# A change to a kernel

A Trainium2 kernel in Tile. Each change is traced through the code before it is run; then its result is given, and at the end why.

## The inputs

From the reference program:

~~~python
D_MODEL = 1024
BATCH = 1
SEQ = 1024
DEPTH = 1
DEC_BATCH = 1
DEC_SEQ = 1024
PAST_LEN = 128
D_MIX = D_MODEL
MLA_HEADS = 4
NOPE_DIM = 128
ROPE_DIM = 64
V_DIM = 128
QK_DIM = NOPE_DIM + ROPE_DIM
Q_LORA = 256
KV_LORA = 128
ROPE_THETA = 10000.0
Q_BLOCK = 128
MLA_WIDTH = MLA_HEADS * V_DIM
FOURIER_WIDTH = D_MIX - MLA_WIDTH
F_GROUPS = 8
F_GROUP_DIM = FOURIER_WIDTH // F_GROUPS
D_IN = Q_LORA + KV_LORA + ROPE_DIM + FOURIER_WIDTH
D_FF = int(math.ceil(8 * D_MODEL / 3 / 256) * 256)
N_MOD = 6
EPS = 1e-6
kernel_name = "hybrid_mla_fnet_adaln_encoder"
_drawn_inputs = setup_inputs
def setup_inputs(seed: int = 0) -> dict:
    key = jax.random.key(seed)
    ks = jax.random.split(key, 24)
    f32 = jnp.float32
    def nrm(k, shape, fan_in, mult=1.0):
        return jax.random.normal(k, shape, f32) * (mult * fan_in ** -0.5)
    def gain(k, shape):
        return 1.0 + 0.05 * jax.random.normal(k, shape, f32)
    return {
        "x_prompt": jax.random.normal(ks[0], (BATCH, SEQ, D_MODEL), f32),
        "x_sample": jax.random.normal(ks[1], (DEC_BATCH, DEC_SEQ, D_MODEL), f32),
        "c_prompt": jax.random.normal(ks[2], (BATCH, D_MODEL), f32),
        "c_sample": jax.random.normal(ks[3], (DEC_BATCH, D_MODEL), f32),
        "w_ada": nrm(ks[4], (DEPTH, D_MODEL, N_MOD * D_MODEL), D_MODEL, 0.5),
        "b_ada": 0.02 * jax.random.normal(ks[5], (DEPTH, N_MOD * D_MODEL), f32),
        "g_mix": gain(ks[6], (DEPTH, D_MODEL)),
        "w_in": nrm(ks[7], (DEPTH, D_MODEL, D_IN), D_MODEL),
        "g_q_lat": gain(ks[8], (DEPTH, Q_LORA)),
        "w_uq": nrm(ks[9], (DEPTH, Q_LORA, MLA_HEADS * QK_DIM), Q_LORA),
        "g_kv_lat": gain(ks[10], (DEPTH, KV_LORA)),
        "w_ukv": nrm(ks[11], (DEPTH, KV_LORA, MLA_HEADS * (NOPE_DIM + V_DIM)), KV_LORA),
        "w_four": nrm(ks[12], (DEPTH, F_GROUPS, F_GROUP_DIM, F_GROUP_DIM), F_GROUP_DIM),
        "w_out": nrm(ks[13], (DEPTH, D_MIX, D_MODEL), D_MIX),
        "g_ffn": gain(ks[14], (DEPTH, D_MODEL)),
        "w_gate": nrm(ks[15], (DEPTH, D_MODEL, D_FF), D_MODEL),
        "w_up": nrm(ks[16], (DEPTH, D_MODEL, D_FF), D_MODEL),
        "w_down": nrm(ks[17], (DEPTH, D_FF, D_MODEL), D_FF),
        "g_final": gain(ks[18], (D_MODEL,)),
    }
def setup_inputs(seed=0):
    import zlib
    import numpy as np
    out = dict(_drawn_inputs(seed))
    spreads = {}
    factors = {'b_ada': 2.799,
     'g_mix': 6.41,
     'g_q_lat': 8.0,
     'w_uq': 3.144,
     'g_kv_lat': 8.0,
     'g_ffn': 3.898}
    for name, (base, spread) in spreads.items():
        noise = np.random.default_rng([zlib.crc32(name.encode()), seed]).standard_normal(out[name].shape)
        drawn = base * np.exp(spread * noise) if base else spread * noise
        out[name] = __import__('jax').numpy.asarray(drawn.astype(out[name].dtype))
    for name, factor in factors.items():
        out[name] = (out[name] * factor).astype(out[name].dtype)
    return out
~~~

## The kernel

This version passes the check below. Parts that the changes do not touch are left out, as marked.

~~~python
import functools
import math
from contextlib import ExitStack
import numpy as np
import concourse.bass as bass
import concourse.tile as tile
from concourse import mybir
from concourse.masks import make_identity
from concourse._compat import with_exitstack
F32 = mybir.dt.float32
F32R = mybir.dt.float32r
BF16 = mybir.dt.bfloat16
# ... lines 13 to 17 left out
P = 128
D = 1024
N = 1024
NC = D // P
# ... lines 22 to 32 left out
FF = 2816
NF = FF // P
# ... lines 35 to 47 left out
def hybrid_encoder_kernel(ctx: ExitStack, tc: tile.TileContext, a: dict):
# ... lines 49 to 52 left out
    def split(hi, lo, src, eng=None):
        here["a"] = nc.scalar.copy(hi, src).ins
        here["v"] = (eng or nc.vector).tensor_tensor(out=lo, in0=src, in1=rd(hi), op=ALU.subtract).ins
    def first(early, late):
# ... lines 57 to 63 left out
    def mm3(out, lh, ll, rh, rl, first, last, cont=False):
        nc.tensor.matmul(out, lh, rh, start=first, stop=False, skip_group_check=cont)
        nc.tensor.matmul(out, lh, rl, start=False, stop=False, skip_group_check=cont)
        here["t"] = nc.tensor.matmul(out, ll, rh, start=False, stop=last, skip_group_check=cont).ins
# ... lines 68 to 101 left out
    wo_d = dram.tile([P, 4, D], F32, name="wo_d")
    wm_d = [dram.tile([P, 4, D], F32, name=f"wm_d{s}") for s in range(2)]
    wn_d = dram.tile([NY2, D], F32, name="wn_d")
# ... lines 105 to 107 left out
    fo_d = [dram.tile([N, D], F32, name=f"fo_d{s}") for s in range(2)]
    x2_d = [dram.tile([N, D], F32, name=f"x2_d{s}") for s in range(2)]
    s_d = [dram.tile([7, NF // 2, P, 512], F32, name=f"s_d{s}") for s in range(2)]
    t_d = dram.tile([4, NF // 2, P, 512], F32, name="t_d")
# ... lines 112 to 140 left out
    with ExitStack() as st:
# ... lines 142 to 144 left out
        pp = st.enter_context(tc.tile_pool(name="p1_ps", bufs=8, space=PSUM, reuse_waits="tile"))
        def bank():
            return pp.tile([P, 512], F32, tag="b", name="bank")
        def xtile():
            return w2.tile([P, D], F32, tag="x", name="xt", bufs=4)
# ... lines 150 to 199 left out
        def fold_q(wukT):
            for h in range(HEADS):
                ps = bank().rearrange("p (a b) -> p a b", a=4)
                for c in range(2):
                    nc.tensor.matmul(ps[:, c, :], wuqT[:, h, c * P : (c + 1) * P], wukT[:, h, :], start=True, stop=True)
                    nc.vector.scalar_tensor_tensor(
                        out=wq[:, c, h * P : (h + 1) * P], in0=ps[:, c, :], scalar=gq[:, c : c + 1], in1=gkvr,
# ... lines 207 to 211 left out
        def fold_out(h, wo2, wuvT, outs):
            for g in range(2):
                gs = slice(512 * g, 512 * g + 512)
                ps = bank()
                nc.tensor.matmul(ps, wuvT[:, h, :], wo2[:, h % 2, gs], start=True, stop=True)
                nc.vector.tensor_scalar(out=outs[g], in0=ps, scalar1=gq[:, 2:3], scalar2=None, op0=ALU.mult)
# ... lines 218 to 231 left out
        def extras():
            cols1 = [(2 * D, D), (5 * D, D)]
# ... lines 234 to 256 left out
            for g in range(2):
# ... lines 258 to 262 left out
                for c in range(4):
                    k, i = c // 2, c % 2
                    ps = bank()
                    for q in range(2):
                        with tc.issue_after(here["t"]):
                            nc.tensor.matmul(ps[64 * q : 64 * q + 64, :], lw[:, 2 * i + q, 64 * k : 64 * k + 64], wo4[i][:, q, gs],
                                             start=True, stop=True)
                    for s in range(2):
                        so = stile("so")
                        nc.vector.tensor_tensor(out=so, in0=ps, in1=ga[s], op=ALU.mult)
# ... lines 273 to 284 left out
        def wz_split(i, t):
            for b in range(0, 4, 2):
                split(wz_h[:, i + b : i + b + 2, :], wz_l[:, i + b : i + b + 2, :], t[:, b : b + 2, :])
        def prep_wcs(i, wf):
            ps = bank().rearrange("p (a b) -> p a b", a=4)
            for p in range(4):
                nc.tensor.matmul(ps[:, p, :], wf[:, p, (i % 2) * P : (i % 2 + 1) * P], c2, start=True, stop=True)
            for v, sl in ((ps[:, :, 0:64], slice(0, NCOS)), (ps[:, :, 64:128], slice(NZC, NCS))):
# ... lines 293 to 296 left out
            v = ps[:, :, 64:128:32].unsqueeze(1).broadcast_to([P, 3, 4, 2])
# ... lines 298 to 314 left out
        def squares(k, ms):
            for u in range(2):
                jk = w.tile([P, D], BF16, tag="junk", name="junk", bufs=1)
# ... lines 318 to 343 left out
        def flip(k, g):
# ... lines 345 to 363 left out
            if k == 0:
                gs = slice(2 * g, 2 * g + 2)
                split(st1["hh", k][:, gs], st1["hl", k][:, gs], hf[:, gs])
        def evenodd(k, root=None):
# ... lines 368 to 371 left out
            for i, op in enumerate((ALU.add, ALU.subtract)):
# ... lines 373 to 383 left out
                for g in range(2):
                    gs = slice(4 * g, 4 * g + 4)
                    split(fh[:, gs], fl[:, gs], f[:, gs])
# ... lines 387 to 424 left out
        def z_square(pz, mz):
            jk = w.tile([P, D], BF16, tag="junk", name="junk", bufs=1)
# ... lines 427 to 429 left out
        def z_out(k, u, pz, sk, rz):
# ... lines 431 to 446 left out
            split(kv[:, 0, :], kv[:, 1, :], sk[:, QL : QL + KVL])
# ... lines 448 to 454 left out
        def latents(k, u):
# ... lines 456 to 468 left out
            split(both[:, 0], both[:, 1], pl)
# ... lines 470 to 515 left out
        wo2 = [wo_load(0, wide("hf", (P, 2, D)))]
# ... lines 517 to 531 left out
        wo2.append(wo_load(1, wide("hl1", (P, 2, D))))
# ... lines 533 to 614 left out
        def pair(k):
# ... lines 616 to 623 left out
            def prepare(kk):
                scale_t(kk)
                st1["steps"] = evenodd(kk)
                next(st1["steps"])
            def between(c):
# ... lines 629 to 634 left out
                else:
                    if k + 1 < nk:
                        next(st1["steps"], None)
                        next(st1["steps"], None)
# ... lines 639 to 642 left out
            if k + 1 < nk:
                with tc.issue_after(here["zc"]):
                    next(st1["steps"], None)
# ... lines 646 to 661 left out
        def raw_tile(name):
            return wr.tile([P, NT], F32, tag="raw", name=name, bufs=8)
        for _ in range(8):
            raw_tile("raw")
# ... lines 666 to 670 left out
        def table_load(k):
            for c in range(2):
                raws[k, c] = raw_tile("raw")
                nc.sync.dma_start(raws[k, c][:, : (NT, 512)[k]], a[("tcos", "tsin")[k]][:, c, :])
        table_load(0)
        cor = raw_tile("raw")
        nc.sync.dma_start(cor[:, :NTE], a["tcor"])
        def zcos_split(s, eng=None):
            z = [wr.tile([P, 4, NCOS], F32R, tag=f"z{i}", name=f"zh{i}", bufs=1) for i in range(2)]
            for c in range(0, 4, 2):
                split(z[0][:, c : c + 2], z[1][:, c : c + 2], zc[s][:, c : c + 2, :NCOS], eng)
            return z
        def nyq_split():
            for s in range(2):
                ss = slice(NNYQ * s, NNYQ * s + NNYQ)
                split(zn[0][:, :, ss], zn[1][:, :, ss], zc[s][:, :, NCOS:])
# ... lines 687 to 690 left out
        def wm_loads(s, g, h):
            raw = [raw_tile("wraw")[:, :512] for _ in range(2)]
            for c in range(2):
                here["wraw"] = nc.sync.dma_start(raw[c], wm_d[s][:, 2 * h + c, 512 * g : 512 * g + 512]).ins
            return raw
        def wm_half(s, g, h, pool, raw=None):
# ... lines 697 to 701 left out
            raw = wm_loads(s, g, h) if raw is None else raw
            for c in range(2):
                if h == 0:
                    split(wm[0][:, c, :], wm[1][:, c, :], raw[c])
                else:
                    nc.scalar.activation(wm[0][:, c, :], raw[c], AF.Copy, scale=cmask[:, 6:7])
                    nc.vector.scalar_tensor_tensor(out=wm[1][:, c, :], in0=raw[c], scalar=cmask[:, 6:7],
# ... lines 709 to 713 left out
        split(zxs[0], zxs[1], zx)
        z0 = zcos_split(0)
        for c in range(2):
            split(tb[0][0][:, c, :], tb[0][1][:, c, :], raws[0, c])
# ... lines 718 to 731 left out
    S = {}
# ... lines 733 to 749 left out
        S[s] = (lat, ckv)
# ... lines 751 to 782 left out
    def absorb_q(s, b, h, bankf):
# ... lines 784 to 789 left out
        split(qa[0], qa[1], pq[:, :256])
        S["qa", s, b, h] = qa
    def stage3_loads():
        for tag, n, bufs in (("qp", 512, 4), ("hv", 512, 2), ("sk", 512, 2), ("gah", 512, 1), ("qa0", 256, 3), ("qa1", 256, 3),
                             ("ckv0", 1024, 1), ("ckv1", 1024, 1), ("ql0", 512, 2), ("ql1", 512, 2), ("rc", 512, 1), ("rs", 512, 1)):
# ... lines 795 to 801 left out
        for i in range(2):
            last = nc.sync.dma_start(rd(ql[i]), lat_d[0][:, i, 0:2, 0:256]).ins
        def then(out, in_):
            nonlocal last
            with tc.issue_after(last):
                last = nc.sync.dma_start(out, in_).ins
        then(rc, a["ropec"])
        then(rs, a["ropes"])
        S["ld"] = last
# ... lines 811 to 816 left out
    with ExitStack() as st:
# ... lines 818 to 820 left out
        pp = st.enter_context(tc.tile_pool(name="p2_ps", bufs=1, space=PSUM, reuse_waits="tile"))
# ... lines 822 to 828 left out
        for tag, n, bufs in (("wm010", 2, 1), ("wm110", 2, 1), ("wn1", 1, 1), ("A0", 2, 1), ("A1", 2, 1), ("B0", 2, 1), ("B1", 2, 1),
                             ("wnh", 1, 1), ("wn0", 1, 1), ("wm001", 2, 1), ("wm101", 2, 1)):
# ... lines 831 to 840 left out
        def zsplit(s, zcos=None):
# ... lines 842 to 844 left out
            with behind() if s == 0 else ExitStack():
                for c in range(0, 4, 2):
                    split(zsin[0][:, c : c + 2], zsin[1][:, c : c + 2], zs[s][:, c : c + 2, :])
            zh[s] = (zcos, zsin)
        def dft(s, mid=None):
            z = zh.pop(s)
            A = [w.tile([P, 2, 512], F32R, tag=f"A{i}", name=f"A{i}", bufs=1) for i in range(2)]
            last = [w.tile([P, 2, 2], F32R, tag=f"An{i}", name=f"An{i}", bufs=1) for i in range(2)]
            B = [w.tile([P, 2, 512], F32R, tag=f"B{i}", name=f"B{i}", bufs=1) for i in range(2)]
# ... lines 854 to 856 left out
            for q in (0, 2, 1) if s == 0 else (0, 1):
# ... lines 858 to 873 left out
                else:
                    parts = [(A[i][:, q, :], last[i][:, q, :]) for i in range(2)]
                split(parts[0][0][:, :256], parts[1][0][:, :256], pe[:m, :256])
                split(parts[0][0][:, 256:], parts[1][0][:, 256:], po[:m, :256])
                split(parts[0][1], parts[1][1], pe[:m, 256:NTE])
# ... lines 879 to 889 left out
            for q in range(2):
# ... lines 891 to 897 left out
                split(B[0][:, q, :], B[1][:, q, :], pb)
            return A, B, nyt, last
# ... lines 900 to 912 left out
        def prep_wm(s, gs, ready=None):
            wms.setdefault(s, {})
            for g in gs:
                wnr, raw = ready or prep_loads(s, g)
                wn = wn1 if ready else prep_wn(s, g, wnr)
                with ExitStack() as st:
# ... lines 919 to 921 left out
                    halves = [wm_half(s, g, h, w, raw[h]) for h in range(2)]
                    wms[s][g] = halves, list(wn)[-1]
        def fourier_out(s, ABn, j, g):
            A, B, ny, last = ABn
            (wc, wd), wn = wms[s][g]
# ... lines 927 to 929 left out
            for q in range(2):
                mm3(pa, A[0][:, q, js], A[1][:, q, js], wc[0][:, q, :], wc[1][:, q, :], q == 0, False)
# ... lines 932 to 939 left out
            if j == 0:
                pn = bank2()
                for q in range(2):
                    mm3(pn[:2, :], last[0][:, q, :], last[1][:, q, :], wc[0][:, q, :], wc[1][:, q, :], q == 0, False)
# ... lines 944 to 949 left out
        with behind():
            for c in range(2):
                split(tb[1][0][:, c, :], tb[1][1][:, c, :], raws[1, c][:, :512])
# ... lines 953 to 962 left out
        def mod2(c):
            if c + 3 < NC:
                mod2_load(c + 3)
            if c == 0:
                chunks["ps"] = bank2("d")
            wt = chunks.pop(c)
            for j in range(4):
                nc.tensor.matmul(chunks["ps"][32 * j : 32 * j + 32, :], scT[:, c, :], wt[:, j, :],
                                 start=(c == 0), stop=(c == NC - 1))
        def mod2_load(c):
            chunks[c] = wa.tile([P, 4, 512], F32, tag="wada2", name="wada2", bufs=4)
            nc.sync.dma_start(chunks[c], a["w_ada"][c * P : (c + 1) * P, 3 * D : 3 * D + 2048].rearrange("p (j n) -> p j n", n=512))
# ... lines 975 to 983 left out
        for s in range(2):
            for t in range(8):
# ... lines 986 to 1011 left out
                if s == 0:
# ... lines 1013 to 1019 left out
                    if t in (4, 6):
                        c = t // 2 - 2
                        with behind():
                            split(wq_h[:, c, :], wq_l[:, c, :], rd(wq_l[:, c, :]))
            if s == 0:
                mr = wa.tile([P, 512], F32, name="modrow2")
                def last_mod():
                    mod2(NC - 2)
                    mod2(NC - 1)
                    here["mr"] = nc.vector.tensor_copy(mr, chunks.pop("ps")).ins
# ... lines 1030 to 1037 left out
    wv = [tl.tile([P, HEADS, D], F32R, tag=f"wv{i}", name=f"wv{i}") for i in range(2)]
# ... lines 1039 to 1042 left out
    def out_load(s, b, u):
        r0 = (2 * b + u) * P
        x2 = tl.tile([P, D], F32, tag="x2", name="x2", bufs=2)
# ... lines 1046 to 1055 left out
    def norm2(s, b, u, pool):
# ... lines 1057 to 1060 left out
        xn = pool.tile([P, D], F32, tag="xn", name="xn", bufs=1)
        sq = nc.scalar.activation(xn, x2, AF.Square, scale=1.0 / 32.0, accum_out=ms[:, 0:1]).ins
        r = rstd(ms[:, 0:1], 1)
        here["n"] = sq, nc.vector.tensor_scalar(out=xn, in0=x2, scalar1=r[:, 0:1], scalar2=None, op0=ALU.mult).ins
        S["xn", s, b, u] = xn
    def flip_h(s, b, u):
        r0 = (2 * b + u) * P
        xn = S.pop(("xn", s, b, u))
        for g in range(2):
            ht = tl.tile([P, 4, P], F32, tag="ht", name="ht", bufs=2)
            pt = tbank("pht")
            for c in range(4):
                nc.tensor.transpose(pt[:, c, :], xn[:, (4 * g + c) * P : (4 * g + c + 1) * P], ident)
# ... lines 1074 to 1088 left out
    with ExitStack() as st:
        w = st.enter_context(tc.tile_pool(name="p3", bufs=1, side="right", reuse_waits="tile"))
        pp = st.enter_context(tc.tile_pool(name="p3_ps", bufs=1, space=PSUM, reuse_waits="tile"))
        st.enter_context(E0)
        st.enter_context(E3)
        def scores(s, b, h, u):
# ... lines 1095 to 1097 left out
            ps = pp.tile([P, N], F32, tag="s", name="ps_s", bufs=2)
            for g in range(2):
                gs = slice(512 * g, 512 * g + 512)
                o = ps[:, gs]
# ... lines 1102 to 1110 left out
            nc.vector.tensor_reduce(out=mx, in_=ps, axis=AX.X, op=ALU.max)
            ins = nc.vector.tensor_scalar(out=nb, in0=mx, scalar1=-SCALE, scalar2=None, op0=ALU.mult).ins
            if "late" in S:
                first(ins, S.pop("late"))
            p = w.tile([P, N], F32, tag="p", name="p", bufs=3)
            nc.scalar.activation(p, ps, AF.Exp, bias=nb, scale=SCALE, accum_out=sm)
# ... lines 1117 to 1120 left out
        def flip_p(s, b, h, u):
# ... lines 1122 to 1129 left out
            for g in range(2):
# ... lines 1131 to 1133 left out
                split(pth[:, 4 * g : 4 * g + 4, u, :], ptl[:, 4 * g : 4 * g + 4, u, :], pt)
        def values(s, b, h):
# ... lines 1136 to 1143 left out
            split(o[0][:, h, :], o[1][:, h, :], po[:, :256])
# ... lines 1145 to 1147 left out
            S["ga"] = e.tile([P, 512], F32, tag="gah", name="gah")
            nc.sync.dma_start(S["ga"], ga_d[32 * g + s, :].partition_broadcast(P))
        def comb_h(s, c):
            A = e.tile([P, 4, 512], F32, tag="lat00", name="hca")
            B = e.tile([P, 4, 512], F32, tag="lat01", name="hcb")
# ... lines 1153 to 1161 left out
        def wv_load(s, g):
            gs = slice(512 * g, 512 * g + 512)
            raw4 = (w if s == 0 else e).tile([P, 4, 512], F32, tag=f"lat{1 - s}{g}", name="wvr4")
            for h in range(HEADS):
                raw = raw4[:, h, :]
                nc.sync.dma_start(raw, wo_d[:, h, gs])
                if s == 1:
                    nc.gpsimd.tensor_tensor(out=raw, in0=raw, in1=S["ga"], op=ALU.mult)
                S["wv", h, g] = raw
# ... lines 1171 to 1174 left out
        def wv_split(i):
            h, g = i % 4, i // 4
            gs = slice(512 * g, 512 * g + 512)
            with behind():
                split(wv[0][:, h, gs], wv[1][:, h, gs], S.pop(("wv", h, g)))
# ... lines 1180 to 1195 left out
            todo[k].append(lambda i=i: add_x(i))
        for u in range(2):
            todo[60 + u].append(lambda u=u: out_load(1, 2, u))
        for k in range(nit + 4):
            if k >= nit:
                i = k - nit
                out_proj(1, 2, i // 2, i % 2)
                S["tail", i] = here["v"]
                if i == 1:
                    norm2(1, 2, 0, tl)
                    S["tail", 5], S["tail", 6] = here["n"]
            if k < nit:
                s, b, h, u = items[k]
                scores(s, b, h, u)
                nxt = items[k + 8 - k % 8] if k + 8 - k % 8 < nit else None
                i = k % 8
                if nxt is not None:
                    if i == 0 and k > 0:
                        load_q(*nxt[:2])
                    if i == 3 and nxt[1] == 0:
                        load_seq(nxt[0], w)
                    if i in (3, 4):
                        rope_q(*nxt[:2], i - 3, gbank)
                    if i in (5, 6):
                        rope_flip(*nxt[:2], i - 5, tbank)
                if u == 1 and k + 1 < nit:
                    absorb_q(*items[k + 1][:3], gbank)
            if 0 <= k - 1 < nit:
                flip_p(*items[k - 1])
                if k == nit:
                    S["tail"] = here["a"], here["v"]
            if 0 <= k - 3 < nit and (k - 3) % 2 == 1:
                values(*items[k - 3][:3])
                if k == nit + 2:
                    S["tail", 4], S["tail", 7] = here["v"], here["a"]
            m = k - 11
            if 0 <= m < 8 * NOUT:
                out_step(*divmod(m // 8, 4), m % 8)
                if m % 8 in (1, 3) and k + 1 < nit:
                    S["late"] = here["n"][1]
            for f in todo.get(k, ()):
                f()
    with ExitStack() as st:
        w = st.enter_context(tc.tile_pool(name="p5", bufs=1, reuse_waits="tile"))
        HK = (0, 5, 1, 6, 4, 3, 2)
        HSRC = {0: (0, 0), 1: (4, 0), 3: (4, 1), 4: 0, 5: 1, 6: 2, 2: 3}
# ... lines 1242 to 1249 stand in the diff
                k = HK[i]
                src = h2_d[s][:, HSRC[k][0] : HSRC[k][0] + 4, 512 * HSRC[k][1] : 512 * HSRC[k][1] + 512] \
                    if isinstance(HSRC[k], tuple) else hc_d[s][:, :, HSRC[k], :]
                if HSTAGE[s][i] is None:
# ... lines 1254 to 1259 stand in the diff
                        nc.sync.dma_start(t[:, c : c + 2, :], src[:, c : c + 2, :])
                    raw[k] = t
            ahead = 4 if s == 0 else 2
            then = {0: 4, 1: 5, 4: 6} if s == 0 else {i: i + 2 for i in range(5)}
# ... lines 1264 to 1272 stand in the diff
            for i, k in enumerate(HK):
                H[k] = [quad(f"H{k}{j}", F32R) for j in range(2)]
                for c in range(0, 4, n):
                    if HSTAGE[s][i] is None:
# ... lines 1277 to 1292 stand in the diff
                S["xn", 1, 3, u] = xn
        def sums_w(b, out, eng):
            b11, b21, b12, b22 = b
            t3, t2, t4 = (out(i) for i in range(3))
            sub(t3, b22, b12, eng)
            sub(b12, b12, b11, eng)
            sub(t2, b22, b12, eng)
            here["s"] = sub(t4, b21, t2, eng)
            return [b11, t2, b21, t3, b12, t4, b22]
        def norm3(u, jk=None):
            x2 = S.pop(("x2", 1, 3, u))
            nc.gpsimd.dma_start(x2_d[1][(6 + u) * P : (7 + u) * P, :], x2)
            ms = tiny.tile([P, 2], F32, name="ms2")
            if jk is None:
                jk = tl.tile([P, D], BF16, tag="ht", name="jk", bufs=2)
            nc.scalar.activation(jk, x2, AF.Square, scale=1.0 / 32.0, accum_out=ms[:, 0:1])
            r = rstd(ms[:, 0:1], 1)
            return lambda: nc.vector.tensor_scalar(out=S["xn", 1, 3, u], in0=x2, scalar1=r[:, 0:1], scalar2=None, op0=ALU.mult)
        def flip2(b, xn, bankf, hts):
            for g in range(4):
                pt = bankf().rearrange("p (c u t) -> p c u t", c=2, u=2)
                for c in range(2):
                    for u in range(2):
                        nc.tensor.transpose(pt[:, c, u, :], xn[u][:, (2 * g + c) * P : (2 * g + c + 1) * P], ident)
                ht = hts(g).rearrange("p (c t) -> p c t", c=2)
                for c in range(2):
                    cc = 2 * g + c
                    nc.scalar.activation(ht[:, c, :], pt[:, c].rearrange("p u t -> p (u t)"), AF.Identity,
                                         bias=sh2[1][:, cc : cc + 1], scale=s2[1][:, cc : cc + 1])
                nc.sync.dma_start(h2_d[1][:, 2 * g : 2 * g + 2, 256 * b : 256 * b + 256], ht)
        H = {}
        xb = tail.enter_context(tc.tile_pool(name="p4x", bufs=1, side="right", reuse_waits="tile"))
        prep = prep_h(H, 0, 2)
        next(prep)
        r, wc = S.pop("rgu"), quad("H41")
        after_a, after_v = S.pop("tail")
        with tc.issue_after(after_a), tc.issue_after(after_v):
            next(prep)
            next(prep)
            first(here["a"], S.pop(("tail", 5)))
            first(here["v"], S.pop(("tail", 6)))
            first(here["v"], S.pop(("tail", 2)))
# ... lines 1335 to 1341 stand in the diff
                next(prep)
        S["jk3"] = wc[:, 3, :]
        r = wc = None
        norm2(1, 2, 1, xb)
        def prep_step(n):
            with tc.issue_after(here["v"]):
                for _ in range(n):
                    next(prep, None)
        for n in range(4):
            out_proj(1, 3, n // 2, n % 2)
            if n == 1:
                norm3(0)()
            prep_step((2, 0, 0, 0)[n])
            if n == 1:
                hts = quad("H40")
                flip2(2, [S.pop(("xn", 1, 2, u)) for u in range(2)], lambda: tbank("pht").rearrange("p a b -> p (a b)"),
                      lambda g: hts[:, g, :])
                hts = None
        tail.close()
        tail.close()
        w5 = st.enter_context(tc.tile_pool(name="p5b", bufs=1, side="right", reuse_waits="tile"))
        pp = st.enter_context(tc.tile_pool(name="p5_ps", bufs=8, space=PSUM, reuse_waits="tile"))
        def bank():
            return pp.tile([P, 512], F32, tag="b", name="bank")
        def val():
            return w5.tile([P, 512], F32, tag="v", name="val", bufs=VALS)
        def hl(v):
            h = w5.tile([P, 512], F32R, tag="wh", name="wh", bufs=8)
            if "gf" not in S:
                S["gf"] = w5.tile([P, D], F32, name="gf")
                w5.tile([P, 2, 512], F32, tag="ga", name="tdb", bufs=1)
            l = w5.tile([P, 512], F32R, tag="wl", name="wl", bufs=8)
            split(h, l, v)
            return h, l
        gf, first_w = None, None
        order = [fi + half * (NF // 2) for fi in range(NF // 2) for half in range(2)]
        pending = []
        for s in range(2):
            def combos(n, first=False):
                f = order[n]
                if first and n == 1:
                    b = [val() for _ in range(4)]
# ... lines 1384 to 1393 stand in the diff
                for t, e, u in ((a11, 0, 0), (a21, 0, 1), (a12, 4, 0), (a22, 4, 1)):
                    nc.sync.dma_start(t, h2_d[s][:, c + e, 512 * u : 512 * u + 512])
                sb = val()
                add(a22, a21, a22, nc.gpsimd)
                sub(sb, a22, a11, nc.gpsimd)
                sub(a21, a11, a21, nc.gpsimd)
                sub(a12, a12, sb, nc.gpsimd)
                for i, t in enumerate((a22, sb, a21, a12)):
                    nc.gpsimd.dma_start(hc_d[s][:, c, i, :], t)
            def down_combos(f):
                wd_ = a["w_down"]
                b1 = w5.tile([P, 2, 512], F32, tag="ga", name="tdb", bufs=1)
                nc.sync.dma_start(b1, wd_[f * P : f * P + P, :].rearrange("p (a b) -> p a b", a=2))
                r2 = slice((f + NF // 2) * P, (f + NF // 2) * P + P)
                b21 = val()
                nc.sync.dma_start(b21, wd_[r2, :512])
                b22 = val()
                nc.sync.dma_start(b22, wd_[r2, 512:])
                t2 = val()
                b11, b12 = b1[:, 0, :], b1[:, 1, :]
                sub(b11, b12, b11, nc.gpsimd)
                nc.gpsimd.dma_start(t_d[1, f], b11)
                sub(t2, b22, b11, nc.gpsimd)
                nc.gpsimd.dma_start(t_d[2, f], t2)
                sub(b12, b22, b12, nc.gpsimd)
                nc.gpsimd.dma_start(t_d[3, f], b12)
                sub(b21, b21, t2, nc.gpsimd)
                nc.gpsimd.dma_start(t_d[0, f], b21)
            def prod(ps, k, wt, first):
                wh, wl = wt
                for c in range(4):
                    cs = slice(c * P, c * P + P)
                    mm3(ps, wh[:, cs], wl[:, cs], H[k][0][:, c, :], H[k][1][:, c, :], first and c == 0, c == 3, not first)
            def store_s(k, fi, v, eng):
                eng.dma_start(s_d[s][k, fi], v)
            def put_s(fi, A):
                a11, a12, a21, a22 = A[0, 0], A[0, 1], A[1, 0], A[1, 1]
                store_s(0, fi, a11, nc.sync)
                store_s(1, fi, a12, nc.sync)
                store_s(3, fi, a22, nc.sync)
                v1 = val()
                add(v1, a21, a22, nc.gpsimd)
                store_s(4, fi, v1, nc.gpsimd)
                sub(a21, a11, a21, nc.gpsimd)
                store_s(6, fi, a21, nc.gpsimd)
                v2 = val()
# ... lines 1440 to 1444 left out
            if s == 0:
                wts = [hl(w0[i]) for i in range(4)]
# ... lines 1447 to 1451 left out
            A = {}
            late = None
            for n, f in enumerate(order):
                cur, nxt = wts, []
                src = combos(n + 1, s == 0 and n == 0) if n + 1 < NF else None
# ... lines 1457 to 1459 left out
                elif s == 0 and n > 0:
# ... lines 1461 to 1463 left out
                def step(j, ps, k, first, src=src):
                    prod(ps, k, cur[j], first)
                    if s == 0 and n == 0:
                        if j == 0:
                            cur.extend(hl(v) for v in w0[4:])
                            w0.clear()
# ... lines 1470 to 1478 left out
                        if j == 3:
                            src = S["w1"] = sums_w(src, lambda i: val(), nc.vector)
                        src = S["w1"]
                        for i in ((), (), (), (0, 1), (2, 3), (4,), (5, 6))[j]:
                            nxt.append(hl(src[i]))
                        if j == 6:
                            flip2(3, [S.pop(("xn", 1, 3, u)) for u in range(2)], bank, lambda g: val())
                    elif s == 1 and n == 0:
                        if j == 2:
                            with tc.issue_after(here["u2"]):
                                S["w1"] = sums_w(src, lambda i: val(), nc.vector)
# ... lines 1490 to 1494 left out
                    elif src is not None:
                        nxt.append(hl(src[j]))
# ... lines 1497 to 1522 left out
                nc.scalar.activation(p1, p1, AF.Silu)
                nc.vector.tensor_tensor(out=u3, in0=p1, in1=u3, op=ALU.mult)
                step(6, z, 2, False)
                add(u2, z, u2, nc.vector)
                nc.vector.tensor_tensor(out=u2, in0=sg, in1=u2, op=ALU.mult)
                A[0, n % 2] = u2
                A[1, n % 2] = u3
                if n % 2 == 1:
                    late = (n // 2, A)
                    A = {}
                wts = nxt
            put_s(*late)
            ga = w5.tile([P, D], F32, tag="ga", name="ga2", bufs=1)
            if gf is None:
                gf = S["gf"]
                nc.sync.dma_start(gf, a["g_final"].partition_broadcast(P))
            for j in range(2):
                nc.sync.dma_start(ga[:, 512 * j : 512 * j + 512], ga_d[64 + 32 * j + s, :].partition_broadcast(P))
            Hn = {} if s == 0 else None
            held = []
            def prep_last():
                tags = ("H00", "H01", "H50", "H51", "H10", "H11", "H60", "H61", "H40", "H41", "H30")
                raw = {}
                def load(f):
                    raw[f] = quad(("H21", "H31")[f % 2])
                    nc.sync.dma_start(raw[f][:, 0, :], s_d[1][2, f])
                    nc.sync.dma_start(raw[f][:, 1, :], bsrc(2, f))
                load(0)
                for f, tag in enumerate(tags):
                    if f + 1 < len(tags):
                        load(f + 1)
                    yield
                    q = quad(tag, F32R)
                    for i in range(2):
                        split(q[:, 2 * i, :], q[:, 2 * i + 1, :], raw[f][:, i, :])
                        if i == 0:
                            yield
                    raw.pop(f)
                    held.append(q)
                    yield
            if s == 1:
                H.clear()
            prep1 = prep_h(Hn, 1, 1) if s == 0 else prep_last()
            def put_next(f):
                next(prep1, None)
            wd = a["w_down"]
            def bsrc(k, f):
# ... lines 1570 to 1580 stand in the diff
                    bh, bl = hl(raw[:, 1, :])
                    for t in range(4):
                        tt = slice(t * P, t * P + P)
                        mm3(ps[t], ah[:, tt], al[:, tt], bh, bl, first and f == 0, last and f == NF // 2 - 1, not first)
                    if hook is not None:
                        hook(f)
            def resid(v, t, g, ps):
                gs = slice(512 * g[1], 512 * g[1] + 512)
                r0 = 512 * g[0] + P * t
                xr = val()
                nc.gpsimd.dma_start(xr, x2_d[s][r0 : r0 + P, gs])
                nc.vector.tensor_tensor(out=v, in0=(v if ps is None else ps), in1=ga[:, gs], op=ALU.mult)
                add(v, v, xr, nc.gpsimd)
            m, me = {}, {}
            def first_squares(half, t, v):
                m[half, t] = tiny.tile([P, 2], F32, name=f"ms_{half}")
                me[half, t] = tiny.tile([P, 1], F32, name=f"me_{half}")
                jk = val()
                nc.scalar.activation(jk, v, AF.Square, scale=1.0 / 32.0, accum_out=m[half, t][:, 0:1])
                nc.gpsimd.tensor_scalar(out=me[half, t], in0=m[half, t][:, 0:1], scalar1=EPS, scalar2=None, op0=ALU.add)
            def last_part(half, t, v, g, ps, z, m=m, me=me, ga=ga):
                nc.vector.tensor_tensor(out=z, in0=ps, in1=ga[:, 512 * g : 512 * g + 512], op=ALU.mult)
                add(v, v, z, nc.vector)
                nc.scalar.activation(z, v, AF.Square, scale=1.0 / 32.0, accum_out=m[half, t][:, 1:2])
                return rstd(m[half, t][:, 1:2], 1, me[half, t])
            def rows_out(v0, v1, half, g, ps, s=s, last_part=last_part):
                rr = {}
                def scale(t):
                    for j, v in enumerate((v0[t], v1[t])):
                        nc.vector.scalar_tensor_tensor(out=v, in0=v, scalar=rr[t][:, 0:1], in1=gf[:, 512 * j : 512 * j + 512],
                                                       op0=ALU.mult, op1=ALU.mult)
                def store(t):
                    r0 = 512 * half + P * t
                    for j, v in enumerate((v0[t], v1[t])):
                        nc.gpsimd.dma_start(ys[s][r0 : r0 + P, 512 * j : 512 * j + 512], v)
                    v0[t] = v1[t] = None
                def at(i):
                    if 0 <= i - 3 < 4:
                        store(i - 3)
                    if 0 <= i - 2 < 4:
                        scale(i - 2)
                    if i < 4:
                        rr[i] = last_part(half, i, (v0, v1)[g][i], g, ps[i], val())
                        ps[i] = None
                return [functools.partial(at, i) for i in range(7)]
            def hooks(todo, also=None):
                def at(f):
                    if also is not None:
                        also(f)
                    if todo:
                        with behind():
                            todo.pop(0)()
                return at
            X = [bank() for _ in range(4)]
            Y = [bank() for _ in range(4)]
            prod2(X, 0, True, True)
            p1 = [val() for _ in range(4)]
            for t in range(4):
                nc.scalar.copy(p1[t], X[t])
            prod2(Y, 5, True, True, put_next)
            u2 = [val() for _ in range(4)]
            for t in range(4):
                add(u2[t], Y[t], p1[t], nc.vector)
            prod2(X, 1, False, True, put_next)
            c11 = [val() for _ in range(4)]
            for t in range(4):
                resid(c11[t], t, (0, 0), X[t])
            prod2(Y, 6, False, True, put_next)
            u3 = [val() for _ in range(4)]
            for t in range(4):
                add(u3[t], Y[t], p1[t], nc.vector)
            Z = [bank() for _ in range(4)]
            def early0(t):
                resid(u2[t], t, (0, 1), None)
                first_squares(0, t, c11[t])
            def early1(t):
                add(u3[t], Z[t], u3[t], nc.vector)
                resid(u3[t], t, (1, 1), None)
            def early2(t):
                first_squares(1, t, u3[t])
                if s == 1:
                    nc.vector.tensor_tensor(out=c11[t], in0=c11[t], in1=gf[:, :512], op=ALU.mult)
            prod2(Z, 4, True, True, hooks([functools.partial(early0, t) for t in range(4)]
                                          + [functools.partial(resid, p1[t], t, (1, 0), None) for t in range(4)],
                                          put_next if s == 1 else None))
            for _ in prep1:
                pass
            prod2(Y, 3, False, True, hooks([functools.partial(early1, t) for t in range(4)]
                                           + [functools.partial(early2, t) for t in range(4)]))
            steps = rows_out(p1, u3, 1, 0, Y)
            if s == 1:
                ext = quad("H20")
                for t in range(4):
                    tt = slice(t * P, t * P + P)
                    for f, q in enumerate(held):
                        mm3(Z[t], q[:, 0, tt], q[:, 1, tt], q[:, 2, :], q[:, 3, :], False, f == NF // 2 - 1, True)
                        if steps and f % 3 == 2:
                            steps.pop(0)()
                    r = last_part(0, t, u2[t], 1, Z[t], ext[:, t, :])
                    nc.vector.tensor_tensor(out=u2[t], in0=u2[t], in1=gf[:, 512:], op=ALU.mult)
                    for g, v in enumerate((c11[t], u2[t])):
                        nc.vector.tensor_scalar(out=v, in0=v, scalar1=r[:, 0:1], scalar2=None, op0=ALU.mult)
                        nc.sync.dma_start(ys[1][P * t : P * t + P, 512 * g : 512 * g + 512], v)
                break
            def first_combos(f):
                if f == NF // 2 - 2:
                    S["w0"] = combos(0)
            prod2(Z, 2, False, True, hooks(steps, first_combos))
            first_w = [hl(v) for v in S.pop("w0")]
            pending = rows_out(c11, u2, 0, 1, Z)
            X = Y = Z = None
            H = Hn
def _slots():
    ev, od = np.arange(0, 256, 2), np.arange(1, 256, 2)
    t = np.concatenate([ev, [256], 512 - ev[1:], od, 512 - od])
    m = (N - t) % N
    m[0] = 512
    return np.concatenate([t, m])
def _constants():
    slots = _slots()
    f4 = np.float32
    inv = f4(1.0) / (f4(10000.0) ** (np.arange(0, ROPE, 2, dtype=f4) / f4(ROPE)))
    ang = (slots.astype(f4)[:, None] * inv[None, :].astype(f4)).astype(f4)
    c, s = np.cos(ang).astype(f4), np.sin(ang).astype(f4)
    ropec = np.concatenate([c, c], 1).reshape(8, P, ROPE).transpose(1, 0, 2)
    ropes = np.concatenate([-s, s], 1).reshape(8, P, ROPE).transpose(1, 0, 2)
    l = np.arange(32)
    cc = np.arange(GD)
    ch = np.cos(2 * np.pi * cc[:, None] * l[None, :] / GD) / 256.0
    ch[:, 0] *= 0.5
    sh = np.sin(2 * np.pi * cc[:, None] * l[None, :] / GD) / 256.0
    sh[:, 0] = np.cos(np.pi * cc) / 256.0
    c2 = np.zeros((P, P))
    for b in range(2):
        c2[64 * b : 64 * b + 64, 32 * b : 32 * b + 32] = ch
        c2[64 * b : 64 * b + 64, 64 + 32 * b : 64 + 32 * b + 32] = sh
    t = np.concatenate([slots[0:P], slots[2 * P : 3 * P]]).astype(np.int64)
    ke = np.concatenate([slots[:256], [512]]).astype(np.int64)
    ko = slots[256:512].astype(np.int64)
    tcos = np.zeros((256, NT))
    tcos[:, :257] = np.cos(2 * np.pi * ((t[:, None] * ke[None, :]) % N) / N)
    tcos[:, NTE:] = np.cos(2 * np.pi * ((t[:, None] * ko[None, :]) % N) / N)
    tsin = np.sin(2 * np.pi * ((t[:, None] * np.concatenate([ke[:256], ko])[None, :]) % N) / N)
    tsin[0, 256:] = 2 - ko % 4
    tcor = np.zeros((P, NTE))
    tcor[0, :257] = -(ke % 4)
    cmask = np.zeros((P, 7))
    cmask[0:16, 0] = 1
    cmask[16:24, 1] = 1
    cmask[0:8, 2] = 1
    cmask[16:24, 2] = 1
    cmask[8:16, 3] = 1
    cmask[24:48, 0:2] = cmask[0:24, 0:2]
    cmask[24:48, 4:6] = cmask[0:24, 2:4]
    cmask[:, 6] = np.arange(P) % 32 != 0
    r = {
        "ropec": ropec, "ropes": ropes, "c2": c2, "cmask": cmask,
# ... lines 1738 to 1740 left out
def _layout(i):
    slots = _slots()
# ... lines 1743 to 1751 left out
    for s in range(2):
        for j, o in enumerate((2 * D, 2 * D + 512, 5 * D, 5 * D + 512)):
# ... lines 1754 to 1756 left out
    wgu = np.stack([sq["w_gate"], sq["w_up"]]).reshape(2, NC, P, NF, P).transpose(0, 3, 2, 1, 4)
    r = {
# ... lines 1759 to 1768 left out
        "w4": w4t, "w_out": sq["w_out"], "wgu": wgu, "w_down": sq["w_down"], "g_final": np.asarray(i["g_final"]),
# ... lines 1770 to 1774 left out
def kernel(**inputs):
# ... lines 1776 to 1783 left out
    for i in range(2):
        aps[f"y{i}"] = nc.dram_tensor(f"out_{i}_dram", (N, D), F32, kind="ExternalOutput").ap()
# ... lines 1786 to 1790 left out
~~~

## The check

Each version is built for the chip and then run in the instruction-level simulator with its race detector on. The run must end, and the outputs must be finite and agree with the reference within bounds. A version can fail by a data race, a semaphore race, a deadlock, NaN or inf, wrong values, a read of memory that it has not written, or a refusal by the build. The simulator fills memory that was never written with NaN and refuses most reads of bytes that still belong to an earlier tile. Tile gives a tile its slot at its first write; tiles of one tag take their slots in the order in which the code first writes them, while other ready work may be reordered; a deadlock over slots is found when the kernel is built.

## Change 1, to the kernel above

~~~diff
--- before.py
+++ after.py
@@ -1242,8 +1242,10 @@
         HSTAGE = (("H20", "H21", "H30", "H31", "H20", "H21", "X0"), ("H20", "H21", "H30", "H31", "H30", "H20", None))
         def quad(tag, dt=F32):
             return w.tile([P, 4, 512], dt, tag=tag, name=tag, bufs=1)
+        def slot(i, name="draw"):
+            return w.tile([P, 2, 512], F32, tag=f"X{i % 4}", name=name, bufs=1)
         for tag in ("H20", "X0", "X1", "H21", "H30", "H31", "H00", "H41", "H01", "H50", "H51", "H10", "H11", "H40", "H60", "H61"):
-            quad(tag)
+            quad(tag) if tag[0] == "H" else [slot(2 * int(tag[1]) + i) for i in range(2)]
         def prep_h(H, s, n):
             raw = {}
             def load(i):
@@ -1254,6 +1256,10 @@
                     raw[k] = [val() for _ in range(4)]
                     for c in range(4):
                         nc.sync.dma_start(raw[k][c], src[:, c, :])
+                elif HSTAGE[s][i] == "X0":
+                    raw[k] = [slot(c, "hx") for c in range(2)]
+                    for c in range(2):
+                        nc.sync.dma_start(raw[k][c], src[:, 2 * c : 2 * c + 2, :])
                 else:
                     t = quad(HSTAGE[s][i])
                     for c in (0, 2):
@@ -1264,9 +1270,9 @@
             for i in range(ahead):
                 load(i)
                 if s == 0 and i == 0:
-                    S["rgu"] = w.tile([P, 2, 1024], F32, tag="X0", name="rgu0", bufs=1)
+                    S["rgu"] = [slot(j, "rgu0") for j in range(2)]
                     for j in range(2):
-                        nc.sync.dma_start(S["rgu"][:, j, :], a["wgu"][j, 0])
+                        nc.sync.dma_start(S["rgu"][j].rearrange("p a b -> p (a b)"), a["wgu"][j, 0])
                     x3_load()
             if s == 0:
                 yield
@@ -1277,16 +1283,16 @@
                         for cc in range(c, c + n):
                             split(H[k][0][:, cc, :], H[k][1][:, cc, :], raw[k][cc])
                     else:
-                        split(H[k][0][:, c : c + n, :], H[k][1][:, c : c + n, :], raw[k][:, c : c + n, :])
+                        rk = raw[k][c // 2] if HSTAGE[s][i] == "X0" else raw[k][:, c : c + n, :]
+                        split(H[k][0][:, c : c + n, :], H[k][1][:, c : c + n, :], rk)
                     if c + n == 4:
                         raw.pop(k)
                         if i in then:
                             load(then[i])
                     yield
         def x3_load():
-            X1 = quad("X1").rearrange("p a b -> p (a b)")
             for u in range(2):
-                xn = X1[:, D * u : D * u + D]
+                xn = slot(2 + u, "xn3").rearrange("p a b -> p (a b)")
                 x2 = tl.tile([P, D], F32, tag="o0", name="x3", bufs=3) if u == 0 else xn
                 nc.sync.dma_start(x2, fo_d[1][(6 + u) * P : (7 + u) * P, :])
                 S["x2", 1, 3, u] = x2
@@ -1335,7 +1341,7 @@
             first(here["v"], S["tail", 4])
             first(here["a"], S.pop(("tail", 7)))
         with tc.issue_after(S.pop(("tail", 4))):
-            w0 = sums_w([r[:, 0, :512], r[:, 0, 512:], r[:, 1, :512], r[:, 1, 512:]], lambda i: wc[:, i, :], nc.vector)
+            w0 = sums_w([r[i // 2][:, i % 2, :] for i in range(4)], lambda i: wc[:, i, :], nc.vector)
             first(here["s"], S["tail", 3])
             with tc.issue_after(S.pop(("tail", 3))):
                 next(prep)
@@ -1376,18 +1382,20 @@
         gf, first_w = None, None
         order = [fi + half * (NF // 2) for fi in range(NF // 2) for half in range(2)]
         pending = []
+        turn = [0]
         for s in range(2):
-            def combos(n, first=False):
+            def combos(n, first=False, ahead=0):
                 f = order[n]
                 if first and n == 1:
                     b = [val() for _ in range(4)]
                     for i, t in enumerate(b):
                         nc.sync.dma_start(t, a["wgu"][i // 2, f][:, 4 * (i % 2) : 4 * (i % 2) + 4, :].rearrange("p c m -> p (c m)"))
                     return b
-                r = w.tile([P, 2, 1024], F32, tag=f"X{n % 2}", name="rgu", bufs=1)
+                r = [slot(turn[0] + ahead + i, "rgu") for i in range(2)]
+                turn[0] += 2
                 for i in range(2):
-                    nc.sync.dma_start(r[:, i, :], a["wgu"][i, f])
-                b = [r[:, 0, :512], r[:, 0, 512:], r[:, 1, :512], r[:, 1, 512:]]
+                    nc.sync.dma_start(r[i].rearrange("p a b -> p (a b)"), a["wgu"][i, f])
+                b = [r[i // 2][:, i % 2, :] for i in range(4)]
                 return b if n == 1 and s == 1 else sums_w(b, lambda i: val(), nc.vector if n == 0 else nc.gpsimd)
             def comb_h(s, c):
                 a11, a21, a12, a22 = (val() for _ in range(4))
@@ -1570,11 +1578,12 @@
                 r1 = slice(f * P, f * P + P)
                 r2 = slice((f + NF // 2) * P, (f + NF // 2) * P + P)
                 return {0: wd[r1, :512], 1: wd[r2, :512], 2: wd[r2, 512:], 3: t_d[0, f], 4: t_d[1, f], 5: t_d[2, f], 6: t_d[3, f]}[k]
-            def prod2(ps, k, first, last, hook=None):
+            def prod2(ps, k, first, last, hook=None, skip=0):
                 for f in range(NF // 2):
-                    if f % 2 == 0:
-                        raw2 = w.tile([P, 2, 2, 512], F32, tag=f"X{f // 2 % 2}", name="draw", bufs=1)
-                    raw = raw2[:, f % 2]
+                    if f == NF // 2 - 1:
+                        turn[0] -= skip
+                    raw = slot(turn[0])
+                    turn[0] += 1 + (skip if f == NF // 2 - 1 else 0)
                     nc.sync.dma_start(raw[:, 0, :], s_d[s][k, f])
                     nc.sync.dma_start(raw[:, 1, :], bsrc(k, f))
                     ah, al = hl(raw[:, 0, :])
@@ -1684,8 +1693,8 @@
                 break
             def first_combos(f):
                 if f == NF // 2 - 2:
-                    S["w0"] = combos(0)
-            prod2(Z, 2, False, True, hooks(steps, first_combos))
+                    S["w0"] = combos(0, ahead=1)
+            prod2(Z, 2, False, True, hooks(steps, first_combos), 2)
             first_w = [hl(v) for v in S.pop("w0")]
             pending = rows_out(c11, u2, 0, 1, Z)
             X = Y = Z = None
~~~

### Trace

1. The diff, hunk by hunk.
 - `slot(i)` makes a [P, 2, 512] F32 tile on tag `X{i % 4}`, bufs=1. The placeholder loop makes slots 0,1 for "X0" and 2,3 for "X1".
 - `prep_h.load` stages an "X0" source in two slots and fills each with one DMA.
 - `S["rgu"]` becomes slots 0 and 1.
 - The prep split reads through `rk`. `x3_load` takes slots 2 and 3 as xn3.
 - The `w0` operands are re-indexed.
 - `turn` is added. `combos` takes two slots from it, with `ahead`.
 - `prod2` takes one slot per f instead of one tile per pair of f, with `skip`.
 - The last `prod2` of s=0 uses `ahead=1` and skip 2.

2. Space and placement. The old X0 and X1 held 4·512·4 = 8192 bytes each, 16384 in all. The new X0 to X3 hold 2·512·4 = 4096 bytes each, also 16384. The placeholder comprehension yields 0,1 then 2,3, so the four tags stand together where the two stood. Growth is zero.

3. Shapes. Old `r[:, 0, :512]`, `r[:, 0, 512:]`, `r[:, 1, :512]`, `r[:, 1, 512:]` become `r[i // 2][:, i % 2, :]`: i=0 is tile 0 columns 0..511, i=1 tile 0 columns 512..1023, and i=2,3 the same in tile 1. The DMA target `r[i].rearrange("p a b -> p (a b)")` is [P, 1024], as `r[:, i, :]` was. The rearrangement touches only free dimensions and leaves the partition dimension alone.

4. The hx staging. Only HSTAGE[0][6] is "X0", with n=2, so c is 0 and 2. `raw[k][c // 2]` picks tiles 0 and 1, each [P, 2, 512]. Their DMAs read `src[:, 0:2, :]` and `src[:, 2:4, :]`. The destination `H[k][0][:, c : c + 2, :]` matches. The s=1 stage list holds no "X0" and runs n=1, so `c // 2` is never applied to it.

5. Does hx overwrite `w0`? `sums_w` returns b11, b21, b12 and b22 inside rgu0, so slots 0 and 1 stay in use until `cur.extend(hl(v) for v in w0[4:])`. Load(6) follows the split of i=4, on the same bytes as before. Both halves of rgu0 sit under both halves of hx: slot 0 holds b11 and b12 (r[0] rows 0 and 1), slot 1 holds b21 and b22. Each hx half therefore waits for a subset of the accessors that the single old tile waited for. Some `next(prep)` calls are in left-out lines, but their position is unchanged, and no new wait arises.

6. Does `rk` keep a staging tile alive? It is a generator local that still names the H20 tile when `load(4)` writes a new H20 after `raw.pop(k)`. Many lines drop names (`ps[i] = None`, `r = wc = None`), which makes lifetime by name a fair question. The kernel above answers it. At f=9 its `raw2` is the f=8,9 tile on tag X0 (8//2 = 4, even), and the hook then runs `combos(0)`, which writes a new X0 tile and computes on it while `raw2` and `raw` are still bound. That version builds with bufs=1, so a live name without a later access does not hold a slot. `rk` has no access after its split, and the suspicion closes.

7. xn3. For u=1 the DMA writes slot 3 at once and `norm3` works in place. For u=0, slot 2 is first written by `norm3(0)`'s `tensor_scalar`, which covers all 1024 columns. `flip2(3, ...)` reads both at j=6 of n=0. Until then nobody else takes X2 or X3, because `combos(1, True)` draws on `val()`. The flat view [P, 1024] equals D columns, so the slices fit.

8. `turn` in s=0. `combos(2)` takes 0,1; `combos(3)` takes 2,3; the calls run n=2..21, 20 of them, ending at turn 40. This is the old parity assignment: even n on the first pair, odd n on the second. `combos(2)` at n=1 comes after hx, whose split is needed by `step(6, z, 2, ...)` of n=0. `combos(3)` at n=2 comes after the xn3 reads.

9. Ordinary `prod2`. The first starts at turn 40: f=0 slot 0, f=1 slot 1, f=5 at turn 45 slot 1, f=10 at turn 50 slot 2, ending at 51. Each call adds 11. Tile f waits for the reads of the tile four back, whose `hl` splits are already written in the code. With skip=0 the two adjustments add nothing but 1.

10. The last `prod2` of s=0. Six calls precede it, so turn = 40 + 66 = 106. f=0..8 use 106..114. f=9 uses 115, slot 3, leaving turn 116. The hook calls `combos(0, ahead=1)`: turns 117 and 118, slots 1 and 2, leaving turn 118. At f=10, `turn[0] -= 2` gives 116, slot 0; then +3 gives 119. Is any live tile reused? Slots 1 and 2 last held f=7 and f=8, both split already; slot 0 held f=6. The combos data in slots 1 and 2 survives f=10 and is read by `first_w` directly after. No collision, and no wait on a later instruction of the loop.

11. The start of s=1. `combos(1)` takes turns 119 and 120, slots 3 and 0, last used by f=9 and f=10. It is held raw until `sums_w` at j=2 and the `hl` calls up to j=6. `combos(2)` takes 121 and 122, slots 1 and 2, freed after `first_w`. The pairs alternate {3,0} and {1,2}. Twenty-one calls end at 119 + 42 = 161, after `combos(21)` on 159,160 (slots 3,0). The first `prod2` of s=1 begins at slot 1, four turns behind nothing still awaited.

12. Sync-queue waits. Loads of draw tiles wait on splits of earlier tiles. Those splits use `wh`/`wl` slots that earlier matmuls free, as before; one hl pair per operand is unchanged. DRAM sources `s_d` and `t_d` keep their code order with their writers. No new PSUM access exists.

13. Names. `slot` is defined before `prep_h` runs and `turn` before the s loop. `first_combos` is the only caller with `ahead`, and its `prod2` is the only one with skip 2. Printed lines hold no remaining use of `raw2` or of the old X1 quad.

14. Weighing. The riskiest new access is the out-of-order reservation at f=9 and f=10. The counts 117,118 against 116 and then 119 give four distinct slots, which closes it. The stale `rk` is second, closed by the live `raw2` of the passing code. No fault was found in the printed lines, so a pass is expected.

Verdict before the run: it passes the check (chance of passing: 90 in 100).

### Result

The version passed the check. It also gave the right result on a Trainium2 chip.

## Why change 1 passed

A near version deadlocked:

~~~text
DeadlockException: Deadlock detected!
Tile ga2_17431 (needed by I-17432, InstDMACopy from kernel.py::1546) is waiting for a slot of tag 'ga' of pool 'p5b' (bufs=1); all of that tag's slots are held by ga2_12034.
Tile H31_17729 (needed by I-17731, InstDMACopy from kernel.py::1555) is waiting for a slot of tag 'H31' (without tag= or offset=, a tile's tag is its name) of pool 'p5' (bufs=1); all of that tag's slots are held by H31_12875.
Tile H21_17726 (needed by I-17728, InstDMACopy from kernel.py::1555) is waiting for a slot of tag 'H21' (without tag= or offset=, a tile's tag is its name) of pool 'p5' (bufs=1); all of that tag's slots are held by H21_12997.
[cut]
~~~

From that version to this one:

~~~diff
--- before.py
+++ after.py
@@ -1383,6 +1383,7 @@
         order = [fi + half * (NF // 2) for fi in range(NF // 2) for half in range(2)]
         pending = []
+        turn = [0]
         for s in range(2):
-            def combos(n, first=False):
+            def combos(n, first=False, ahead=0):
                 f = order[n]
                 if first and n == 1:
@@ -1391,5 +1392,6 @@
                         nc.sync.dma_start(t, a["wgu"][i // 2, f][:, 4 * (i % 2) : 4 * (i % 2) + 4, :].rearrange("p c m -> p (c m)"))
                     return b
-                r = [slot(2 * n + i, "rgu") for i in range(2)]
+                r = [slot(turn[0] + ahead + i, "rgu") for i in range(2)]
+                turn[0] += 2
                 for i in range(2):
                     nc.sync.dma_start(r[i].rearrange("p a b -> p (a b)"), a["wgu"][i, f])
@@ -1577,9 +1579,10 @@
                 r2 = slice((f + NF // 2) * P, (f + NF // 2) * P + P)
                 return {0: wd[r1, :512], 1: wd[r2, :512], 2: wd[r2, 512:], 3: t_d[0, f], 4: t_d[1, f], 5: t_d[2, f], 6: t_d[3, f]}[k]
-            turn = [0]
-            def prod2(ps, k, first, last, hook=None):
+            def prod2(ps, k, first, last, hook=None, skip=0):
                 for f in range(NF // 2):
+                    if f == NF // 2 - 1:
+                        turn[0] -= skip
                     raw = slot(turn[0])
-                    turn[0] += 1
+                    turn[0] += 1 + (skip if f == NF // 2 - 1 else 0)
                     nc.sync.dma_start(raw[:, 0, :], s_d[s][k, f])
                     nc.sync.dma_start(raw[:, 1, :], bsrc(k, f))
@@ -1691,6 +1694,6 @@
             def first_combos(f):
                 if f == NF // 2 - 2:
-                    S["w0"] = combos(0)
-            prod2(Z, 2, False, True, hooks(steps, first_combos))
+                    S["w0"] = combos(0, ahead=1)
+            prod2(Z, 2, False, True, hooks(steps, first_combos), 2)
             first_w = [hl(v) for v in S.pop("w0")]
             pending = rows_out(c11, u2, 0, 1, Z)
~~~

The weak place is the last `prod2` of s=0. Its hook at f=9 calls `combos(0)`, whose rgu tiles must stay held until `first_w = [hl(v) for v in S.pop("w0")]`, written after the loop. `sums_w` leaves b11, b21, b12 and b22 in those tiles.

In the passing version f=9 has turn 115, slot 3. `combos(0, ahead=1)` takes 117 and 118, slots 1 and 2. `turn[0] -= skip` then gives f=10 turn 116, slot 0, so the last draw tile never needs a slot that `combos` holds.

The near version restarted `turn = [0]` for each s. Its last `prod2` began at 66, so f=9 had 75 (slot 3) and f=10 had 76 (slot 0), while `slot(2 * n + i)` gave `combos(0)` slots 0 and 1. The f=10 tile then waits for the rgu tile in slot 0. That tile is released only by the `hl` splits of `first_w`, whose `wh` and `wl` tiles come after those of f=10 in code order. This is a cycle.

The printed message names only `ga`, `H31` and `H21`, and the X0 entry may be in the cut part. These are likely waits downstream of the cycle. The deciding rule, that tiles of one tag are first written in code order, comes from the check's text.

The trace in hindsight. The forecast was right. Step 10 decided it: 115, then 117 and 118, then 116, then 119 recount correctly, to slots 3, 1, 2, 0 and 3.

Step 5 is false in "slot 0 holds b11 and b12 (r[0] rows 0 and 1), slot 1 holds b21 and b22": by `sums_w`'s unpacking `b11, b21, b12, b22 = b`, slot 0 holds b11 and b21, slot 1 holds b12 and b22. So only slot 1 waits for `cur.extend`, whose `w0[4:]` is b12, t4, b22; slot 0 ends with the first four `hl` calls. The subset argument survives.

Step 5 also rested on left-out lines for where the later `next(prep)` calls stand. The result settles that point, and step 6's doubt over `rk`, for the build.

To carry over. When a rotating slot counter is shared with tiles reserved early from a hook, work out the slots of the reserved tiles and of every loop trip still to come, and check that no such trip needs a slot released only by code after the loop.
